# A change to a kernel

A Trainium2 kernel in raw Bass. Each change is traced through the code before it is run; then its result is given, and at the end why.

## The inputs

From the reference program:

~~~python
D_MODEL = 1024
BATCH = 1
SEQ = 512
DEPTH = 2
GRID_W = 64
CTX_LEN = 256
EPS = 1e-6
N_HEADS = 8
N_KV_HEADS = 2
GQA_GROUP = N_HEADS // N_KV_HEADS
HEAD_DIM = 64
AXIS_DIM = HEAD_DIM // 2
ATT_W = N_HEADS * HEAD_DIM
KV_W = N_KV_HEADS * HEAD_DIM
ATT_SCALE = HEAD_DIM ** -0.5
ROPE_THETA = 10000.0
Q_BLOCK = 128
SC_W = 512
CONV_K = 3
HY_W = 512
HY_ORDER = 2
HY_BANDS = 16
HY_EMB = 1 + 2 * HY_BANDS
HY_FH = 64
HY_FAST_DECAY = 0.3
HY_SLOW_DECAY = 1.5
HY_DECAY_TARGET = 1e-2
PEER_HEADS = 8
PEER_NKEYS = 128
PEER_N = PEER_NKEYS * PEER_NKEYS
PEER_DK = 128
PEER_TOPK = 16
PEER_CHUNK = 128
Q0 = 0
K0 = Q0 + ATT_W
V0 = K0 + KV_W
SC0 = V0 + KV_W
HY0 = SC0 + 3 * SC_W
GT0 = HY0 + (HY_ORDER + 1) * HY_W
IN_W = GT0 + 3 * D_MODEL
kernel_name = 'hybrid_attn_conv_hyena_peer_dit'
~~~

The reference program's inputs, by name, type and shape:

~~~text
x: float32 [1, 512, 1024]
c: float32 [1, 1024]
ctx: float32 [1, 256, 1024]
c_ctx: float32 [1024]
w_mod: float32 [2, 1024, 6144]
b_mod: float32 [2, 6144]
g_norm1: float32 [2, 1024]
g_norm2: float32 [2, 1024]
w_in: float32 [2, 1024, 6912]
q_gain: float32 [2, 64]
k_gain: float32 [2, 64]
sc_conv_w: float32 [2, 3, 512]
hy_conv_w: float32 [2, 3, 1536]
hy_conv_b: float32 [2, 1536]
hy_w1: float32 [2, 33, 64]
hy_b1: float32 [2, 64]
hy_f1: float32 [2, 64]
hy_w2: float32 [2, 64, 64]
hy_b2: float32 [2, 64]
hy_f2: float32 [2, 64]
hy_w3: float32 [2, 64, 2048]
hy_decay: float32 [2, 2, 512]
hy_bias: float32 [2, 2, 512]
w_br_att: float32 [2, 512, 1024]
w_br_sc: float32 [2, 512, 1024]
w_br_hy: float32 [2, 512, 1024]
w_out: float32 [2, 1024, 1024]
peer_wq: float32 [2, 1024, 1024]
peer_subkeys: float32 [2, 8, 2, 128, 64]
peer_u: float32 [2, 16384, 1024]
peer_v: float32 [2, 16384, 1024]
g_final: float32 [1024]
~~~

## The kernel

This version passes the check below. Parts that the changes do not touch are left out, as marked.

~~~python
# ... lines 1 to 3 stand in the diff
import concourse.bass as bass
from concourse import mybir
F32 = mybir.dt.float32
F32R = mybir.dt.float32r
U32 = mybir.dt.uint32
I32 = mybir.dt.int32
ALU = mybir.AluOpType
ACT = mybir.ActivationFunctionType
AX = mybir.AxisListType
P = 128
D = 1024
DEPTH = 2
L_LAT, L_CTX = 512, 256
T_ALL = L_LAT + L_CTX
KD = D // P
NT_LAT, NT_CTX = L_LAT // P, L_CTX // P
NT = NT_LAT + NT_CTX
# ... lines 21 to 24 left out
W_BR = 512
KB_BR = W_BR // P
# ... lines 27 to 52 left out
def dft_tables(length):
# ... lines 54 to 59 left out
    parts = [cos, sin, cos.T, sin.T, np.cos(ang), -np.sin(ang)]
# ... lines 61 to 75 left out
    for a, length in ((0, L_LAT), (4, L_CTX)):
# ... lines 77 to 83 left out
class Steps:
    def __init__(self, eng, sem):
        self.eng, self.sem, self.n = eng, sem, 0
# ... lines 87 to 90 left out
    def wait(self, n=None):
        self.eng.wait_ge(self.sem, self.n if n is None else n)
class Phase:
    count = 0
    def __init__(self, nc, gathers=False):
        self.nc, self.sems, self.gathers = nc, [], gathers
        Phase.count += 1
        self.tag = f"p{Phase.count}"
    def sem(self, name):
        s = self.nc.alloc_semaphore(f"{name}_{self.tag}")
        self.sems.append(s)
        return s
    def __enter__(self):
        self.stack = ExitStack()
        self.block = self.stack.enter_context(self.nc.Block(no_gpsimd_drain=self.gathers))
# ... lines 106 to 111 left out
class Chip:
    def __init__(self, nc, ctx, io):
        self.nc, self.io = nc, io
        self.arena_at, self.views = (nc.sbuf_base + 31) // 32 * 32, {}
        self.arena = ctx.enter_context(nc.sbuf_tensor("arena", [P, 204 * 256], F32))
# ... lines 117 to 129 left out
        self.xs = self.at(0, NT, D)
        self.hT = self.own(24, KD, T_ALL)
        self.hT_low = self.rounded(24, KD, T_ALL)
        self.hT_high = self.rounded(176, KD, T_ALL)
    def at(self, kib, *shape):
        n = int(np.prod(shape))
        v = self.arena[:, int(kib * 256):int(kib * 256) + n]
        return self._shaped(v, shape)
# ... lines 138 to 146 left out
    def warm_up(self, ph, pe, times, bank=7):
        warmed = ph.sem("warmed")
        for _ in range(times):
            last = self.nc.tensor.matmul(self.psum[:, bank * 512:bank * 512 + P], self.ident[:], self.ones[:],
                                         start=True, stop=True)
        last.then_inc(warmed, 1)
        pe.wait_ge(warmed, 1)
# ... lines 154 to 160 left out
    def bank(self, b, width=512, parts=P):
        return self.psum[0:parts, b * 512:b * 512 + width]
def phase_load(c):
    nc, io = c.nc, c.io
# ... lines 165 to 168 left out
        def _(sp):
            sp.dma_start(c.cond[:], io["cond"]).then_inc(cond_in, 16)
        @ph.block.gpsimd
        def _(pool):
            nc.gpsimd.memset(c.ident[:], 0.0).then_inc(made, 1)
            pool.wait_ge(made, 1)
            nc.gpsimd.affine_select(out=c.ident[:], in_=c.ident[:], compare_op=ALU.not_equal, fill=1.0,
                                    base=0, pattern=[[-1, P]], channel_multiplier=1).then_inc(made, 1)
        @ph.block.vector
        def _(dve):
            nc.vector.memset(c.ones[:], 1.0).then_inc(made_ones, 1)
        @ph.block.scalar
        def _(act):
            act.wait_ge(cond_in, 16)
            nc.scalar.activation(c.cond[:], c.cond[:], ACT.Silu).then_inc(cond_done, 1)
# ... lines 184 to 187 left out
class SplitRing:
    def __init__(self, c, ph, blocks, at=48, slots=4, ahead=0, high_at=None):
# ... lines 190 to 212 left out
    def split(self, eng, engine=None, blocks=None, done=None):
        nc = self.c.nc
        for n in range(self.ahead, len(self.blocks)) if blocks is None else blocks:
            s, kt = n % self.slots, self.blocks[n][1]
            eng.wait_ge(self.high_ready, n - self.ahead + 1)
            split(nc, engine or nc.gpsimd, self.high[:, s, 0:kt], self.low[:, s, 0:kt],
                  self.raw[:, s, 0:kt]).then_inc(self.ready if done is None else done, 1)
# ... lines 220 to 226 left out
    def parts(self, n):
        return self.high[:, n % self.slots], self.low[:, n % self.slots]
class Mixing:
    def __init__(self, c, apart):
        self.c, self.apart = c, apart
        if apart:
# ... lines 233 to 239 stand in the diff
            self.hidden, self.mlp_at = c.at(124, T), (197, 199, 193, 201, 203, 203.25)
            self.hTc, self.hTc_low, self.hTc_high = (
                c.own(24, KD, L_CTX), c.rounded(24, KD, L_CTX), c.rounded(32, KD, L_CTX))
            self.qT, self.kT, self.vK = c.at(116, PAIRS, T), c.at(124, KV_HEADS, T_ALL), c.at(96, NT, P)
            self.qkv_at = (168, 173, 178, 183, 185, 190, 192.5, 192.75)
# ... lines 245 to 251 stand in the diff
            self.hT, self.hT_low, self.hT_high = c.hT, c.hT_low, c.hT_high
            self.vN, self.x1N, self.x2T = c.at(116, NT, W_BR), c.at(128, NT, W_BR), c.at(140, KB_BR, T)
            self.ysc, self.yhy = c.own(92, KB_BR, T), c.own(104, KB_BR, T)
            self.cgs, self.cx, self.yc = c.at(152, 2, T), c.at(158, 2, T), c.at(164, 2, T)
            self.uu, self.mirror = c.at(170, 2, T), c.at(104, 2, T // 2)
            self.hidden, self.mlp_at = c.at(107, T), (160, 163, 166, 172, 176, 176.25)
# ... lines 258 to 264 stand in the diff
        self.y_low = [c.rounded(at, KB_BR, T) for at in ys_at]
        self.y_high = [c.rounded(at, KB_BR, T) for at in y_high_at]
        self.yT = self.ys[0]
    def h_of(self, t):
        if self.apart and t >= NT_LAT:
# ... lines 270 to 278 stand in the diff
            return self.spectrum(nt, order)[0:2]
        return self.c.at(170, nt, W_BR), self.c.at(178, nt, W_BR)
class Experts:
    SUM_LAG, FETCH = 2, 3
# ... lines 283 to 290 left out
        self.n_all = len(tiles) * self.per_tile
# ... lines 292 to 309 left out
        self.parts = iter(())
    def sem(self, name):
        s = self.c.nc.alloc_semaphore(f"expert_{name}_{Phase.count}")
        self.sems.append(s)
        return s
# ... lines 315 to 322 left out
        for _ in self.topk(dve, 0):
# ... lines 324 to 397 left out
    def wait(self, dve, apart=False):
# ... lines 399 to 509 left out
    def __init__(self, experts=None, first=0, last=0, steps=1):
        self.experts, self.first, self.n, self.steps = experts, first, last - first, steps
    def place(self, s, part=0, parts=1):
        return self.first + self.n * (s * parts + part + 1) // (self.steps * parts)
    def tensor(self, pe, s, part=0, parts=1):
        if self.experts:
            self.experts.sum_up(pe, self.place(s, part, parts))
    def vector(self, dve, s):
        if self.experts:
            self.experts.dot(dve, self.place(s))
    def scalar(self, act, s):
        if self.experts:
            self.experts.weigh(act, self.place(s))
    def gpsimd(self, pool, s):
        if self.experts:
            self.experts.gather(pool, self.place(s))
class FilterMlp:
    def __init__(self, c, ph, layer, width, at):
        self.c, self.layer, self.width = c, layer, width
# ... lines 529 to 535 left out
        io, layer = self.c.io, self.layer
# ... lines 537 to 552 left out
    def vector(self, dve, i):
        c, b = self.c, C_FIL + 2 * i
        dve.wait_ge(self.summed, i + 1)
        at = (2 + (0 if self.width == L_LAT else 2 * i)) * 512
        c.nc.vector.tensor_scalar(self.a[0:FH, i], c.psum[0:FH, at:at + self.width], c.cols[0:FH, b:b + 1],
                                  c.cols[0:FH, b + 1:b + 2], ALU.add, ALU.mult).then_inc(self.shifted, 1)
# ... lines 559 to 582 left out
    def scalar(self, act, i, hidden):
        act.wait_ge(self.reduced, i + 1)
        out = hidden if i else self.h1
        self.c.nc.scalar.activation(out[0:FH, 0:self.width], self.r[0:FH], ACT.Sin).then_inc(self.sined, 1)
def phase_mod(c, layer, lay):
    nc, io = c.nc, c.io
# ... lines 589 to 599 left out
    with Phase(nc) as ph:
# ... lines 601 to 606 left out
        w_split, hi_ready, halves_done, kept, turned, cols_in, cond_split, dve_done = (ph.sem(s) for s in (
# ... lines 608 to 617 left out
        def _(sp):
            sp.dma_start(c.cols[:], io["cols"][layer]).then_inc(cols_in, 16)
            mlp.sync(sp)
            for n in range(2 * chunks):
                if n >= RAW:
                    sp.wait_ge(w_split, n - RAW + 1)
                sp.dma_start(raw[:, n % RAW], io["w_mod"][layer][n]).then_inc(w_landed[n % RAW], 16)
                if n >= RAW and x_loads:
                    sp.dma_start(*x_loads.pop(0)).then_inc(x_in, 16)
            keep_rows(sp)
        @ph.block.scalar
        def _(act):
            def keep(q):
# ... lines 631 to 659 left out
        def _(pool):
            for i in range(2):
                for _ in mlp.gpsimd(pool, i):
                    pass
# ... lines 664 to 727 left out
def phase_mod_beside(c, layer, lay, share, moves):
    nc, io = c.nc, c.io
    HALF = KD // 2
    SLOTS = 3
    n_all = 2 * (6 * D // 512)
# ... lines 733 to 737 left out
    with Phase(nc, gathers=True) as ph:
        mlp = FilterMlp(c, ph, layer, L_LAT, lay.mlp_at)
        w_landed = [ph.sem(f"w_landed{s}") for s in range(SLOTS)]
        low_dve, low_pool, hi_ready, halves_done, kept, turned, cols_in, cond_split, dve_done = (ph.sem(s) for s in (
            "low_by_vector", "low_by_gpsimd", "high_ready", "halves_done", "rows_kept", "rows_turned", "cols_landed",
            "cond_split", "dve_steps"))
        moved = ph.sem("moved")
# ... lines 745 to 752 left out
        def _(sp):
            sp.dma_start(c.cols[:], io["cols"][layer]).then_inc(cols_in, 16)
            mlp.sync(sp)
            for n in range(n_all):
                if n >= SLOTS:
                    sp.wait_ge(halves_done, n - SLOTS + 1)
                sp.dma_start(raw[n % SLOTS], io["w_mod"][layer][n]).then_inc(w_landed[n % SLOTS], 16)
                if n < len(moves):
                    sp.dma_start(*moves[n]).then_inc(moved, 16)
            sp.wait_ge(moved, 16 * len(moves))
            keep_rows(sp)
        @ph.block.scalar
        def _(act):
            def keep(q):
# ... lines 767 to 783 left out
        def _(pool):
            angles = iter(())
            for n in range(n_all):
                if n % 2:
                    pool.wait_ge(hi_ready, n + 1)
                    split(nc, nc.gpsimd, high[n % SLOTS], low[n % SLOTS], raw[n % SLOTS]).then_inc(low_pool, 1)
                if n in (3, 14):
                    angles = mlp.gpsimd(pool, n // 14)
                next(angles, None)
                share.gpsimd(pool, n)
# ... lines 794 to 884 left out
        def _(sp):
            ring.load(sp, None)
        @ph.block.gpsimd
        def _(pool):
            ring.split(pool, blocks=range(4))
        @ph.block.scalar
        def _(act):
            for j, (k, s) in enumerate(jobs):
                act.wait_ge(value, j + 1)
                nc.scalar.activation(c.hT_high[:, k, span[s]], c.hT[:, k, span[s]], ACT.Copy).then_inc(high, 1)
                if j % 2 and j // 2 < 6:
                    ring.round_one(act, j // 2)
# ... lines 897 to 911 left out
        def _(pe):
            for j, (k, s) in enumerate(jobs):
                if j >= 8:
                    pe.wait_ge(value, j - 7)
                for i, t in enumerate(range(NT_LAT) if s == 0 else range(NT_LAT, NT)):
                    last = nc.tensor.transpose(c.psum[:, (j % 8) * 512 + i * P:(j % 8) * 512 + (i + 1) * P],
                                               xn[:, t, k * P:(k + 1) * P], c.ident[:])
                last.then_inc(turned, 1)
def phase_norm1_apart(c, tiles, s, into, xn, junk, ring_of, by_vector, share, moves=()):
# ... lines 921 to 923 left out
    with Phase(nc, gathers=share.experts is not None) as ph:
# ... lines 925 to 927 left out
        turned, high, value, low, moved = (ph.sem(x) for x in (
            "transposed", "high_ready", "value_ready", "low_ready", "moved"))
        @ph.block.sync
        def _(sp):
            ring.load(sp, None)
            for dst, src in moves:
                sp.dma_start(dst, src).then_inc(moved, 16)
            if moves:
                sp.wait_ge(moved, 16 * len(moves))
        @ph.block.gpsimd
        def _(pool):
            share.gpsimd(pool, 0)
            for k in range(KD):
                share.gpsimd(pool, k + 1)
                if 2 <= k < blocks + 2 and k - 2 not in by_vector:
                    ring.split(pool, blocks=(k - 2,))
# ... lines 944 to 978 left out
        def _(pe):
            share.tensor(pe, 0)
            pe.wait_ge(steps, 1 + n_tiles)
            for k in range(KD):
                if k >= 4:
                    pe.wait_ge(value, k - 3)
                for i in range(n_tiles):
                    last = nc.tensor.transpose(c.psum[:, (k % 4) * 512 + i * P:(k % 4) * 512 + (i + 1) * P],
                                               xn[i][:, k * P:(k + 1) * P], c.ident[:])
                last.then_inc(turned, 1)
                share.tensor(pe, k + 1)
def phase_qkv(c, layer, full, lay, moves=()):
    nc, io = c.nc, c.io
    qT, kT, vN = lay.qT, lay.kT, lay.vK
    sizes = ((2, 640), (2, 640), (2, 640), (2, 256), (4, 320), (640,), (2, 16), (2, 16))
    sqb, qn, qr, kd, tmp, gain, ssq, rr = (c.at(at, *size) for at, size in zip(lay.qkv_at, sizes))
    w = c.rounded(72, 6, KD, P), c.rounded(48, 6, KD, P)
    tiles = list(range(NT))
    with Phase(nc) as ph:
# ... lines 998 to 1000 left out
        qk_read, moved = ph.sem("qk_psum_read"), ph.sem("moved")
# ... lines 1002 to 1004 left out
        def _(sp):
            sp.dma_start(gain, io["gains"][layer:layer + 1].to_broadcast([P, 640])).then_inc(gain_in, 16)
            for dst, src in moves:
                sp.dma_start(dst, src).then_inc(moved, 16)
            if moves:
                sp.wait_ge(moved, 16 * len(moves))
        @ph.block.tensor
        def _(pe):
            def project(t):
# ... lines 1014 to 1017 left out
                parts, at = lay.h_of(t)
# ... lines 1019 to 1045 left out
        def _(act):
            def keep(t):
# ... lines 1048 to 1128 left out
def phase_attention(c, layer, full, lay):
    nc = c.nc
    qT, kT, vN, prob, pT, yT = lay.qT, lay.kT, lay.vK, lay.prob, lay.pT, lay.yT
# ... lines 1132 to 1139 left out
    with Phase(nc) as ph:
        scored, maxed, exped, normed, turned, kept, summed, y_kept, steps = (ph.sem(s) for s in (
# ... lines 1142 to 1147 left out
        def _(sp):
            ring.load(sp, None)
        @ph.block.gpsimd
        def _(pool):
            ring.prepare(pool)
# ... lines 1153 to 1213 left out
        def _(act):
            def keep(u):
# ... lines 1216 to 1255 left out
def feature_job(c, w, at, width, kt, rhs, ahead=None, after=None):
# ... lines 1257 to 1269 left out
def phase_conv_branches(c, layer):
    nc, io = c.nc, c.io
    width = T_ALL
    streams = [(0, L_LAT), (L_LAT, L_CTX)]
    nt = width // P
    ysc = c.own(92, KB_BR, T_ALL)
    x2T = c.at(140, KB_BR, T_ALL)
    vN, x1N = c.at(116, NT, W_BR), c.at(128, NT, W_BR)
# ... lines 1278 to 1287 left out
    with Phase(nc) as ph:
        ring = SplitRing(c, ph, conv_blocks(c, layer), ahead=4)
        restored, proj, a_done, cx_ready, sc_done, conv_done, turned, kept, steps = (ph.sem(s) for s in (
# ... lines 1291 to 1302 left out
        def _(sp):
            ring.load(sp, proj)
        def restore(eng, ks):
            for k in ks:
                eng.tensor_tensor(c.hT[:, k], c.hT_low[:, k].bitcast(F32), c.hT_high[:, k].bitcast(F32), ALU.add).then_inc(restored, 1)
        @ph.block.gpsimd
        def _(pool):
            ring.split(pool)
            pool.wait_ge(proj, len(jobs))
            restore(nc.gpsimd, range(5, KD))
        @ph.block.tensor
        def _(pe):
            def turn(m):
                pe.wait_ge(mirrored, len(halves) * (m + 1))
                if m >= 1:
                    pe.wait_ge(kept, m)
# ... lines 1319 to 1325 left out
            for n in range(len(jobs)):
# ... lines 1327 to 1329 left out
                feature_job(c, ring.parts(n), 1024 * (n % SLOTS), width, KD, (c.hT_high, c.hT_low)).then_inc(proj, 1)
# ... lines 1331 to 1337 left out
        def _(act):
            def keep(m):
                kind, j, _ = jobs[turns[m]]
                act.wait_ge(turned, m + 1)
                nc.scalar.activation((vN if kind == 0 else x1N)[:, 0:nt, j * P:(j + 1) * P],
                                     c.psum[:, TB:TB + nt * P].rearrange("p (t q) -> p t q", q=P), ACT.Copy).then_inc(kept, 1)
# ... lines 1344 to 1352 left out
            for n, (kind, j, b) in enumerate(jobs):
# ... lines 1354 to 1358 left out
                elif kind == "xs":
# ... lines 1360 to 1362 left out
                    nc.scalar.activation(yc[:, j % 2, 0:width], cx[:, j % 2, 0:width], ACT.Copy,
                                         scale=cols(C_SCW, 1, j, KB_BR)).then_inc(a_done, 1)
# ... lines 1365 to 1386 left out
        def _(dve):
            st = Steps(dve, steps)
            for n, (kind, j, b) in enumerate(jobs):
# ... lines 1390 to 1401 left out
                elif kind != "cg":
                    out = x2T[:, j] if kind == 2 else uu[:, turns.index(n) % 2]
                    i = kind * KB_BR + j
                    dve.wait_ge(a_done, acts[n])
# ... lines 1406 to 1412 stand in the diff
    vN, x1N, x2 = lay.vN, lay.x1N, lay.x2
    cgs, cx, yc, uu, mirror = lay.cgs, lay.cx, lay.yc, lay.uu, lay.mirror
    jobs = conv_jobs()
    H0 = 3 * KB_BR
    turns = [n for n, x in enumerate(jobs) if x[0] in (0, 1)]
    acts = [sum(x[0] != "bg" for x in jobs[:n + 1]) for n in range(len(jobs))]
    SLOTS, TB = 3, 3 * 512
    AHEAD = 3
    STORE_LAG = 4
    with Phase(nc, gathers=True) as ph:
# ... lines 1423 to 1428 stand in the diff
            return c.cols[:, i:i + 1]
        def psum_read(n):
            kind, j, _ = jobs[n]
            return {"cg": (a_done, acts[n]), "xs": (cx_ready, j + 1), "bg": (sc_done, j + 1)}.get(
                kind, (conv_done, n - H0 + 1))
        def slot(n):
            return c.bank(n % SLOTS)
        @ph.block.sync
        def _(sp):
            def store(n):
                kind, j, _ = jobs[n]
                if kind == "bg":
                    sp.wait_ge(sc_done, j + 1)
                    sp.dma_start(keep_ysc[:, j], yc[:, j % 2]).then_inc(sc_stored[j % 2], 16)
# ... lines 1443 to 1448 stand in the diff
                    sp.dma_start(ring.raw[:, n % AHEAD], ring.blocks[n][0]).then_inc(ring.landed[n % AHEAD], 16)
                if n >= STORE_LAG:
                    store(n - STORE_LAG)
# ... lines 1452 to 1457 stand in the diff
                share.gpsimd(pool, n)
                if AHEAD <= n + AHEAD - 1 < len(jobs):
                    ring.split(pool, blocks=(n + AHEAD - 1,))
        @ph.block.tensor
        def _(pe):
            def turn(m):
                pe.wait_ge(mirrored, m + 1)
                if m >= 1:
                    pe.wait_ge(kept, m)
# ... lines 1467 to 1471 left out
            for n in range(len(jobs)):
# ... lines 1473 to 1475 left out
                feature_job(c, ring.parts(n), 512 * (n % SLOTS), width, KD, (lay.hT_high, lay.hT_low),
                            after=lambda k: share.tensor(pe, n, k, KD)).then_inc(proj, 1)
# ... lines 1478 to 1485 left out
        def _(act):
            def keep(m):
                kind, j, _ = jobs[turns[m]]
                act.wait_ge(turned, m + 1)
                nc.scalar.activation((vN if kind == 0 else x1N)[:, 0:nt, j * P:(j + 1) * P],
                                     c.psum[:, TB:TB + nt * P].rearrange("p (t q) -> p t q", q=P), ACT.Copy).then_inc(kept, 1)
# ... lines 1492 to 1498 left out
            for n, (kind, j, b) in enumerate(jobs):
# ... lines 1500 to 1505 left out
                elif kind == "xs":
# ... lines 1507 to 1509 left out
                    nc.scalar.activation(yc[:, j % 2], cx[:, j % 2], ACT.Copy, scale=cols(C_SCW, 1, j, KB_BR)).then_inc(a_done, 1)
                elif kind != "bg":
# ... lines 1512 to 1516 left out
                    else:
# ... lines 1518 to 1521 left out
                        else:
                            act.wait_ge(sc_done, KB_BR)
# ... lines 1524 to 1562 left out
def dft_views(c, length, at=48):
    nt, half = length // P, length // 2
    first, out = at, {}
    for name, tiles, w in (("cos", nt // 2, length), ("sin", nt // 2, length), ("cos_back", nt, half),
                           ("sin_back", nt, half), ("filter_cos", nt, length), ("filter_sin", nt, length)):
        out[name] = c.at(at, tiles, w)
        at += tiles * w / 256
    out["all"] = c.at(first, int((at - first) * 256))
    return out
def spectrum_jobs(nt):
    return [(w, f) for f in range(nt) for w in ("re", "im")] + [("top", 0)]
def phase_spectrum(c, layer, length, order, lay):
    nc, io = c.nc, c.io
    nt = length // P
    which = 0 if length == L_LAT else 1
# ... lines 1578 to 1587 left out
    with Phase(nc) as ph:
        tab_in, w3_in, dec_in, bias_in, made, abs_d, win_d, hw_d, ab_d, normed, steps, folded, sums, kept = (ph.sem(s) for s in (
# ... lines 1590 to 1592 left out
        def _(sp):
            sp.dma_start(w3[0:FH, :], io["hy_w3"][layer][:, order * 2 * W_BR:(order + 1) * 2 * W_BR]).then_inc(w3_in, 16)
            sp.dma_start(absdec, io["hy_decay"][layer][order:order + 1].to_broadcast([P, W_BR])).then_inc(dec_in, 16)
            sp.dma_start(bias[0:1, :], io["hy_bias"][layer][order:order + 1]).then_inc(bias_in, 16)
            if order == 0:
                sp.dma_start(tab["all"], io[f"dft{length}"]).then_inc(tab_in, 16)
        @ph.block.tensor
        def _(pe):
# ... lines 1601 to 1620 left out
            for n, (what, ft) in enumerate(jobs):
                if n >= 4:
                    pe.wait_ge(kept, n - 3)
                src = 1 if what == "im" else 0
# ... lines 1625 to 1647 left out
        def _(dve):
# ... lines 1649 to 1669 left out
            for n, (what, ft) in enumerate(jobs):
# ... lines 1671 to 1676 left out
                dst = kre_b if what == "top" else (kre if what == "re" else kim)[:, ft]
# ... lines 1678 to 1682 left out
    io = c.io
    return [(c.at(126, 2 * W_BR)[0:FH, :], io["hy_w3"][layer][:, order * 2 * W_BR:(order + 1) * 2 * W_BR]),
            (c.at(130, W_BR), io["hy_decay"][layer][order:order + 1].to_broadcast([P, W_BR]))]
def phase_spectrum_beside(c, layer, order, lay, share, keep):
    nc, io = c.nc, c.io
    nt, length = NT_LAT, L_LAT
# ... lines 1689 to 1691 left out
    KEPT = 4
# ... lines 1693 to 1698 left out
    with Phase(nc, gathers=True) as ph:
        tab_in, next_in, bias_in, made, abs_d, win_d, hw_d, ab_d, normed, steps, folded, sums, kept = (ph.sem(s) for s in (
# ... lines 1701 to 1705 left out
        def _(sp):
# ... lines 1707 to 1713 left out
            for n, (what, ft) in enumerate(jobs):
# ... lines 1715 to 1717 left out
                else:
                    sp.dma_start(keep[:, (nt if what == "im" else 0) + ft], kept_at[:, n % KEPT]).then_inc(stored[n % KEPT], 16)
# ... lines 1720 to 1725 left out
        def _(pe):
# ... lines 1727 to 1746 left out
            for n, (what, ft) in enumerate(jobs):
                if n >= 3:
                    pe.wait_ge(kept, n - 2)
                src = 1 if what == "im" else 0
# ... lines 1751 to 1778 left out
        def _(pool):
            for n in range(nt + len(jobs)):
                share.gpsimd(pool, n)
        @ph.block.vector
        def _(dve):
            st = Steps(dve, steps)
            def fold(t):
# ... lines 1786 to 1794 left out
                nc.vector.scalar_tensor_tensor(out=hw[:, t, W_BR:2 * W_BR], in0=hw[:, t, W_BR:2 * W_BR], scalar=-2.0,
                                               in1=hw[:, t, 0:W_BR], op0=ALU.mult, op1=ALU.add).then_inc(folded, 1)
            for t in range(nt):
# ... lines 1798 to 1800 left out
                nc.vector.tensor_tensor(hw[:, t].rearrange("p (d n) -> p d n", d=2),
                                        c.psum[:, 0:1024].rearrange("p (d n) -> p d n", d=2),
                                        win[:, t].unsqueeze(1).to_broadcast([P, 2, W_BR]), ALU.mult).then_inc(hw_d, 1)
# ... lines 1804 to 1809 left out
            for n, (what, ft) in enumerate(jobs):
                share.vector(dve, nt + n)
                rows, dst = (1, kre_b) if what == "top" else (P, kept_at[:, n % KEPT])
                wf = c.consts[0:rows, 8:9] if ft == 0 else 1.0 / length
                if what != "top" and n >= KEPT:
                    dve.wait_ge(stored[n % KEPT], 16 * (n // KEPT))
                dve.wait_ge(sums, n + 1)
                nc.vector.scalar_tensor_tensor(out=dst[0:rows], in0=c.bank(bank_of[n], 512, rows), scalar=wf, in1=rnorm[0:rows],
                                               op0=ALU.mult, op1=ALU.mult).then_inc(kept, 1)
                if n == 0:
# ... lines 1820 to 1826 stand in the diff
    tab = lay.tables(length)
    kre, kim, kre_b = lay.spectrum(nt, order)
# ... lines 1829 to 1840 stand in the diff
        def back_parts(n):
            if order == 0:
                return c.bank(B0 + 2 * (n % 2)), c.bank(B0 + 1 + 2 * (n % 2))
            bank = c.bank(B0 + n % 4, length)
            return bank[:, 0:half], bank[:, half:length]
        @ph.block.sync
        def _(sp):
            for dst, src in moves:
                sp.dma_start(dst, src).then_inc(moved, 16)
            if moves:
# ... lines 1851 to 1857 stand in the diff
                if f >= 2:
                    pe.wait_ge(read, f - 1)
                for i, (table, src) in enumerate(((tab["cos"], s if even else d), (tab["sin"], d if even else s))):
# ... lines 1861 to 1867 stand in the diff
                    pe.wait_ge(taken, 2 * (n - 1))
                for which, out in enumerate(back_parts(n)):
                    for f in range(nt):
                        y, table = (yre, tab["cos_back"]) if (f < h) == (which == 0) else (yim, tab["sin_back"])
                        if order == 0:
                            x, w = table[:, f, n * P:(n + 1) * P], y[:, f]
# ... lines 1874 to 1884 stand in the diff
                b = back_parts(n)[1]
                nc.scalar.activation(tmp[3 * (n % 2)][:, 0:W_BR if order == 0 else half], b, ACT.Copy).then_inc(b_kept, 1)
        @ph.block.vector
        def _(dve):
            st = Steps(dve, steps)
            nc.vector.tensor_tensor(d, z, image, ALU.subtract).then_inc(paired, 1)
# ... lines 1891 to 1896 stand in the diff
                    dve.wait_ge(prod, f)
                st.do(nc.vector.tensor_tensor(tmp[0], ure, kre[:, f], ALU.mult))
                st.do(nc.vector.tensor_tensor(tmp[1], uim, kim[:, f], ALU.mult))
                st.do(nc.vector.tensor_tensor(tmp[2], ure, kim[:, f], ALU.mult))
                nc.vector.tensor_tensor(tmp[3], uim, kre[:, f] if f else kre_b, ALU.mult).then_inc(read, 1)
                st.wait()
                dve.wait_ge(read, f + 1)
                st.do(nc.vector.tensor_tensor(yre[:, f], tmp[0], tmp[1], ALU.subtract))
# ... lines 1905 to 1912 stand in the diff
                a = back_parts(n)[0]
                b = tmp[3 * (n % 2)][:, 0:width]
                dve.wait_ge(b_kept, n + 1)
                nc.vector.tensor_tensor(tmp[1][:, 0:width], a, b, ALU.add).then_inc(taken, 1)
                nc.vector.tensor_tensor(tmp[2][:, 0:width], a, b, ALU.subtract).then_inc(taken, 1)
                if order == 0:
                    outs = ((z[:, n], x1N[:, t0 + n]), (image[:, n], x1N[:, t0 + h + n]))
# ... lines 1920 to 1922 left out
                for i, (out, gate) in enumerate(outs):
                    dve.wait_ge(taken, 2 * n + 1 + i)
                    nc.vector.tensor_tensor(out, tmp[1 + i][:, 0:width], gate, ALU.mult).then_inc(kept, 1)
# ... lines 1926 to 1930 left out
def phase_merge(c, layer, lay):
    nc, io = c.nc, c.io
    width = lay.tokens
    ys, y_high, y_low = lay.ys, lay.y_high, lay.y_low
    h_high, h_low = (lay.hT_high, lay.hT_low) if lay.apart else (c.rounded(164, KD, T_ALL), c.hT_low)
    mT = c.own(lay.mT_at, KD, width)
    sig, tmp = lay.sig, lay.tmp
    gates = [(br, i) for br in range(3) for i in range(KD)]
    n_all = 2 * len(gates)
    SLOTS = 4
    AHEAD = (0, 2, KD + 2)
    with Phase(nc) as ph:
# ... lines 1943 to 1949 left out
        def _(sp):
            ring.load(sp, proj)
        @ph.block.gpsimd
        def _(pool):
            ring.split(pool)
        @ph.block.tensor
        def _(pe):
            c.warm_up(ph, pe, 14)
            for n in range(n_all):
# ... lines 1959 to 1965 left out
                else:
                    job = feature_job(c, ring.parts(n), 1024 * (n % SLOTS), width, KD, (h_high, h_low),
                                      (lambda k: pe.wait_ge(h_split, k + 1)) if n == 0 and not lay.apart else None)
# ... lines 1969 to 1972 left out
        def _(act):
            def round_y(br):
                if br == 2:
                    act.wait_ge(proj, 2 * KD)
                nc.scalar.activation(y_high[br][:, :, 0:width], ys[br][:, :, 0:width], ACT.Copy).then_inc(y_rounded, 1)
            for k in range(0 if lay.apart else KD):
                nc.scalar.activation(h_high[:, k, 0:width], c.hT[:, k, 0:width], ACT.Copy).then_inc(h_rounded, 1)
# ... lines 1980 to 1990 left out
        def _(dve):
# ... lines 1992 to 1996 left out
            for k in range(0 if lay.apart else KD):
                dve.wait_ge(h_rounded, k + 1)
                split(nc, nc.vector, h_high[:, k, 0:width], h_low[:, k, 0:width], c.hT[:, k, 0:width]).then_inc(h_split, 1)
            for g, (br, i) in enumerate(gates):
# ... lines 2001 to 2006 left out
                dst = tmp[:, g % 2, 0:width] if br else mT[:, i, 0:width]
                nc.vector.tensor_tensor(dst, sig[:, g % 2, 0:width], slot(2 * g + 1), ALU.mult).then_inc(gated, 1)
# ... lines 2009 to 2011 left out
def phase_out(c, layer, full, lay):
    nc, io = c.nc, c.io
    T = lay.tokens
    mT, m_low, m_high = c.own(lay.mT_at, KD, T), c.rounded(lay.mT_at, KD, T), c.rounded(lay.m_high_at, KD, T)
    rows = [c.at(160, D), c.at(164, D)]
    tmp = c.at(152, 2, D)
    nt = NT if full else NT_LAT
# ... lines 2019 to 2029 left out
        def _(sp):
            ring.load(sp, None)
            for s in range(streams):
                sp.dma_start(rows[s], spread_row(c, layer, GT1, s)).then_inc(gate_in[s], 16)
            for s in range(streams):
                sp.dma_start(rows_a[s], spread_row(c, layer, SC2, s)).then_inc(norm_in, 16)
                sp.dma_start(rows_b[s], spread_row(c, layer, SH2, s)).then_inc(norm_in, 16)
            sp.wait_ge(norm_in, 32 * streams)
        @ph.block.gpsimd
        def _(pool):
            ring.split(pool, blocks=(0, 1, 4, 5, 6, 7))
        @ph.block.scalar
        def _(act):
            for k in range(KD):
                nc.scalar.activation(m_high[:, k, 0:width], mT[:, k, 0:width], ACT.Copy).then_inc(m_rounded, 1)
            ring.round_ahead(act, -1, proj)
            for t in range(nt):
                act.wait_ge(steps, t + 1)
                if t >= 2:
                    act.wait_ge(sq, t - 1)
                nc.scalar.activation(junk[:, t % 2], c.xs[:, t], ACT.Square, accum_out=c.stat[:, 0, t:t + 1]).then_inc(sq, 1)
# ... lines 2051 to 2086 left out
def phase_norm2(c, layer, full):
# ... lines 2088 to 2092 left out
    with Phase(nc) as ph:
        gate_in = ph.sem("gate_landed")
        ring = SplitRing(c, ph, query_blocks(c, layer)[:4])
        _, ms, root, steps = norm_sems(ph)
        ready, turned, kept, low = (ph.sem(s) for s in ("h2_ready", "transposed", "high_kept", "low_kept"))
        @ph.block.sync
        def _(sp):
            ring.load(sp, None)
            for s in range(2 if full else 1):
                sp.dma_start(c.at(128 + 4 * s, D), spread_row(c, layer, GT2, s)).then_inc(gate_in, 16)
            sp.wait_ge(gate_in, 32 if full else 16)
        @ph.block.gpsimd
        def _(pool):
            ring.prepare(pool)
# ... lines 2107 to 2109 left out
        def _(act):
            act.wait_ge(ms, 1)
            nc.scalar.activation(c.stat[:, 1, 0:len(tiles)], c.stat[:, 1, 0:len(tiles)], ACT.Sqrt).then_inc(root, 1)
            for t in tiles:
                act.wait_ge(turned, t + 1)
                nc.scalar.activation(high[:, :, t * P:(t + 1) * P], turned_tile(t), ACT.Copy).then_inc(kept, 1)
        @ph.block.vector
        def _(dve):
            def low_part(t):
                dve.wait_ge(kept, t + 1)
# ... lines 2120 to 2133 left out
        def _(pe):
            for t in tiles:
                pe.wait_ge(ready, t + 1)
                if t >= 4:
                    pe.wait_ge(low, t - 3)
                for k in range(KD):
                    last = nc.tensor.transpose(c.psum[:, (t % 4) * 1024 + k * P:(t % 4) * 1024 + (k + 1) * P],
                                               h2N[:, t, k * P:(k + 1) * P], c.ident[:])
                last.then_inc(turned, 1)
def phase_query(c, layer, full, experts):
    nc, io = c.nc, c.io
    width = T_ALL if full else L_LAT
    nt = width // P
# ... lines 2147 to 2153 left out
    with Phase(nc, gathers=True) as ph:
        ring = SplitRing(c, ph, query_blocks(c, layer), ahead=4)
        keys_in, proj, kept, scored, score_kept, pad = (ph.sem(s) for s in (
# ... lines 2157 to 2160 left out
        def _(sp):
            ring.load(sp, proj)
            sp.dma_start(keys, io["keys"][layer]).then_inc(keys_in, 16)
        @ph.block.gpsimd
        def _(pool):
            ring.split(pool)
            pool.wait_ge(proj, PH)
            nc.gpsimd.memset(scores[:, len(units)], 0.0).then_inc(pad, 1)
            experts.start_gpsimd(pool)
        @ph.block.tensor
        def _(pe):
# ... lines 2172 to 2180 left out
            for h in range(PH):
                ring.wait(pe, h)
                if h >= 2:
                    pe.wait_ge(kept, h - 1)
                feature_job(c, ring.parts(h), 1024 * (h % 2), width, KD, (h2_high, c.hT_low)).then_inc(proj, 1)
                if h == GROUP:
                    pe.wait_ge(keys_in, 16)
                    pe.wait_ge(kept, GROUP)
                    score(0)
            pe.wait_ge(kept, PH)
# ... lines 2191 to 2193 left out
        def _(act):
            def keep(g):
# ... lines 2196 to 2199 left out
            for h in range(PH):
                ring.round_ahead(act, h, proj)
                act.wait_ge(proj, h + 1)
                nc.scalar.activation(qTs[h][:, 0:width], c.psum[:, (h % 2) * 1024:(h % 2) * 1024 + width],
                                     ACT.Copy).then_inc(kept, 1)
                if h == GROUP:
                    keep(0)
            experts.start_scalar(act)
            for g in range(1, groups):
                keep(g)
        @ph.block.vector
# ... lines 2211 to 2218 stand in the diff
        @ph.block.tensor
        def _(pe):
            experts.sum_up(pe, last)
        @ph.block.scalar
        def _(act):
            experts.weigh(act, last)
        @ph.block.vector
        def _(dve):
            experts.dot(dve, last)
def phase_final(c, out):
    nc, io = c.nc, c.io
    tiles = list(range(NT_LAT))
    gain, y = c.at(136, D), c.at(140, NT_LAT, D)
    with Phase(nc) as ph:
# ... lines 2233 to 2235 left out
        def _(act):
            act_norm(c, act, tiles, sq, ms, root)
        @ph.block.vector
        def _(dve):
            st = Steps(dve, steps)
            dve_norm(c, dve, st, tiles, sq, ms, root)
            dve.wait_ge(gain_in, 16)
            for t in tiles:
                nc.vector.scalar_tensor_tensor(out=y[:, t], in0=c.xs[:, t], scalar=c.stat[:, 0, t:t + 1], in1=gain,
                                               op0=ALU.mult, op1=ALU.mult).then_inc(ready, 1)
        @ph.block.sync
        def _(sp):
            sp.dma_start(gain, io["g_final"].to_broadcast([P, D])).then_inc(gain_in, 16)
            for t in tiles:
                sp.wait_ge(ready, t + 1)
                sp.dma_start(out[t * P:(t + 1) * P, :], y[:, t]).then_inc(stored, 16)
            sp.wait_ge(stored, 16 * NT_LAT)
def first_stages_beside(c, layer, lay, experts, at):
# ... lines 2254 to 2279 stand in the diff
        c = Chip(nc, ctx, io)
        phase_load(c)
        lay = Mixing(c, apart=False)
        phase_mod(c, 0, lay)
        phase_norm1(c, 0)
        phase_qkv(c, 0, True, lay)
        phase_attention(c, 0, True, lay)
        phase_conv_branches(c, 0)
# ... lines 2288 to 2294 stand in the diff
        experts = Experts(c, 0, range(NT), (4, 0, 4, 0, 4, 4))
        phase_query(c, 0, True, experts)
        latents = NT_LAT * experts.per_tile + 8
        phase_experts(c, experts, latents)
        lay = Mixing(c, apart=True)
        moves = first_stages_beside(c, 1, lay, experts, latents)
        phase_qkv(c, 1, False, lay, moves)
# ... lines 2302 to 2305 left out
        experts = Experts(c, 1, range(NT_LAT), (0, 4, 0, 4))
# ... lines 2307 to 2346 left out
    for length in (L_LAT, L_CTX):
        out[f"dft{length}"] = dft_tables(length)
    for layer in range(n_l):
# ... lines 2350 to 2355 left out
    arrays, io = {}, {}
    for name, a in layouts(inputs).items():
        arrays[f"in_{name}"] = a
        io[name] = nc.dram_tensor(f"in_{name}", a.shape, mybir.dt.from_np(a.dtype), kind="ExternalInput").ap()
# ... lines 2360 to 2364 left out
~~~

## The check

Each version is built for the chip and then run in the instruction-level simulator with its race detector on. The run must end, and the outputs must be finite and agree with the reference within bounds. A version can fail by a data race, a semaphore race, a deadlock, NaN or inf, wrong values, a read of memory that it has not written, or a refusal by the build. The simulator fills memory that was never written with NaN and refuses most reads of bytes that still belong to an earlier tile.

## Change 1, to the kernel above

~~~diff
--- before.py
+++ after.py
@@ -1,3 +1,4 @@
+import itertools
 import math
 from contextlib import ExitStack
 import numpy as np
@@ -233,7 +234,7 @@
             self.tokens = T = L_LAT
             self.streams = [(0, L_LAT)]
             self.hT, self.hT_low, self.hT_high = c.own(136, KD, T), c.rounded(136, KD, T), c.rounded(152, KD, T)
-            self.vN, self.x1N, self.x2T = c.at(0, NT_LAT, W_BR), c.at(8, NT_LAT, W_BR), c.at(120, KB_BR, T)
+            self.vN, self.x1N, self.x2T = c.at(0, NT_LAT, W_BR), c.at(8, NT_LAT, W_BR), c.at(8, KB_BR, T)
             self.x2, self.yhy = c.at(201, T), c.own(193, KB_BR, T)
             self.cgs, self.cx, self.yc = c.at(92, 2, T), c.at(124, 2, T), c.at(128, 2, T)
             self.uu, self.mirror = c.at(92, 2, T), c.at(124, 2, T // 2)
@@ -245,7 +246,7 @@
             self.prob, self.pT, self.soft_at = c.at(168, 4, T_ALL), c.at(48, 2, NT * L_LAT), 180
             ys_at, y_high_at = (80, 40, 193), (24, 32, 24)
             self.mT_at, self.m_high_at, self.sig, self.tmp = 116, 176, c.own(168, 2, T), c.own(172, 2, T)
-            self.conv_tmp, self.differences = (112, 114, 116, 118), 184
+            self.conv_tmp, self.differences = ((189, 191, 193, 195), (152, 154, 156, 158)), (197, 160)
         else:
             self.tokens = T = T_ALL
             self.streams = [(0, L_LAT), (L_LAT, L_CTX)]
@@ -258,7 +259,7 @@
             self.qT, self.kT, self.vK = c.at(116, PAIRS, T), c.at(128, KV_HEADS, T_ALL), c.at(134, NT, P)
             self.qkv_at = (143, 148, 153, 158, 160, 166, 169, 169.5)
             self.prob, self.pT, self.soft_at = c.at(92, 4, T_ALL), c.at(146, 2, NT * L_LAT), 170
-            self.conv_tmp, self.differences = (188, 190, 192, 194), 196
+            self.conv_tmp, self.differences = ((188, 190, 192, 194),) * 2, (196, 196)
             ys_at, y_high_at = (80, 92, 104), (152, 188, 152)
             self.mT_at, self.m_high_at, self.sig, self.tmp = 116, 168, c.own(140, 2, T), c.own(146, 2, T)
         self.ys = [c.own(at, KB_BR, T) for at in ys_at]
@@ -270,9 +271,9 @@
             return (self.hTc_high, self.hTc_low), slice((t - NT_LAT) * P, (t - NT_LAT + 1) * P)
         return (self.hT_high, self.hT_low), slice(t * P, (t + 1) * P)
     def tables(self, length):
-        return dft_views(self.c, length, at=168 if self.apart else 48)
+        return dft_views(self.c, length, at=80 if self.apart else 48)
     def spectrum(self, nt, order):
-        at = ((96, 104, 189), (16, 128, 201))[order] if self.apart else (152, 160, 168)
+        at = ((152, 160, 201), (168, 124, 96))[order] if self.apart else (152, 160, 168)
         return [self.c.at(x, *shape) for x, shape in zip(at, ((nt, W_BR), (nt, W_BR), (W_BR,)))]
     def products(self, nt, order):
         if self.apart:
@@ -1406,7 +1407,7 @@
                     dwconv(c, st, out, slot(n), streams, cols(C_HYW, 0, i, 3 * KB_BR), cols(C_HYW, 2, i, 3 * KB_BR), conv_done)
             dve.wait_ge(proj, len(jobs))
             restore(nc.vector, range(5))
-def phase_conv_beside(c, layer, lay, share, keep_ysc, keep_x2):
+def phase_conv_beside(c, layer, lay, share, keep_ysc, keep_x2, keep):
     nc = c.nc
     width, nt, half = L_LAT, NT_LAT, L_LAT // 2
     streams = [(0, L_LAT)]
@@ -1423,6 +1424,7 @@
         ring = SplitRing(c, ph, conv_blocks(c, layer), at=80, slots=AHEAD, ahead=AHEAD, high_at=189)
         proj, a_done, cx_ready, sc_done, conv_done, turned, kept, steps, mirrored = (ph.sem(s) for s in (
             "projected", "act_done", "cx_ready", "sc_done", "conv_done", "transposed", "turned_kept", "dve_steps", "mirrored"))
+        kept_high = ph.sem("rounded_tokens_stored")
         sc_stored, x2_stored = [ph.sem(f"sc_stored{i}") for i in range(2)], ph.sem("x2_stored")
         def cols(base, tap, tile, tiles):
             i = base + tap * tiles + tile
@@ -1443,6 +1445,7 @@
                 elif kind == 2:
                     sp.wait_ge(conv_done, n - H0 + 1)
                     sp.dma_start(keep_x2[:, j], x2).then_inc(x2_stored, 16)
+            sp.dma_start(*keep).then_inc(kept_high, 16)
             for n in range(AHEAD, len(jobs) + STORE_LAG):
                 if n < len(jobs):
                     sp.wait_ge(proj, n - AHEAD + 1)
@@ -1452,6 +1455,7 @@
             for i in range(2):
                 sp.wait_ge(sc_stored[i], 16 * KB_BR // 2)
             sp.wait_ge(x2_stored, 16 * KB_BR)
+            sp.wait_ge(kept_high, 16)
         @ph.block.gpsimd
         def _(pool):
             for n in range(len(jobs)):
@@ -1820,7 +1824,7 @@
                     dve.wait_ge(kept, 1)
                     nc.vector.tensor_copy(kre_b, dst).then_inc(copied, 1)
                     dve.wait_ge(copied, 1)
-def phase_long_conv(c, length, order, lay, moves=()):
+def phase_long_conv(c, length, order, lay, share, moves=()):
     nc = c.nc
     nt, h, half = length // P, length // P // 2, length // 2
     t0 = 0 if length == L_LAT else NT_LAT
@@ -1829,12 +1833,12 @@
     vN, x1N, x2T = lay.vN, lay.x1N, lay.x2T
     yhy = lay.yhy
     yre, yim = lay.products(nt, order)
-    tmp = [c.at(x, W_BR) for x in lay.conv_tmp]
-    z, image, d = vN[:, t0:t0 + h], vN[:, t0 + h:t0 + nt], c.at(lay.differences, h, W_BR)
+    tmp = [c.at(x, W_BR) for x in lay.conv_tmp[order]]
+    z, image, d = vN[:, t0:t0 + h], vN[:, t0 + h:t0 + nt], c.at(lay.differences[order], h, W_BR)
     s = z
     n_back = h if order == 0 else KB_BR
     B0 = 0 if lay.apart else 4
-    with Phase(nc) as ph:
+    with Phase(nc, gathers=share.experts is not None) as ph:
         b_kept, paired, spec, read, prod, steps, back, taken, kept, moved = (ph.sem(x) for x in (
             "b_kept", "pairs_ready", "spectrum_ready", "spectrum_read", "product_ready", "dve_steps", "back_summed",
             "back_taken", "back_kept", "moved"))
@@ -1851,7 +1855,8 @@
                 sp.wait_ge(moved, 16 * len(moves))
         @ph.block.tensor
         def _(pe):
-            c.warm_up(ph, pe, 4, bank=3)
+            if not lay.apart:
+                c.warm_up(ph, pe, 4, bank=3)
             pe.wait_ge(paired, 2)
             for f in range(nt):
                 even = f < h
@@ -1861,7 +1866,9 @@
                     for t in range(h):
                         last = nc.tensor.matmul(c.bank(2 * (f % 2) + i), table[:, t, f * P:(f + 1) * P], src[:, t],
                                                 start=(t == 0), stop=(t == h - 1))
+                        share.tensor(pe, f, i * h + t, 2 * h + 1)
                 last.then_inc(spec, 1)
+                share.tensor(pe, f)
             pe.wait_ge(prod, nt)
             for n in range(n_back):
                 if order == 0 and n >= 2:
@@ -1874,11 +1881,20 @@
                         else:
                             x, w = y[:, f, n * P:(n + 1) * P], table[:, f, :]
                         last = nc.tensor.matmul(out, x, w, start=(f == 0), stop=(f == nt - 1))
+                        share.tensor(pe, nt + n, which * nt + f, 2 * nt + 1)
                 last.then_inc(back, 1)
+                share.tensor(pe, nt + n)
+        @ph.block.gpsimd
+        def _(pool):
+            for n in range(nt + n_back):
+                share.gpsimd(pool, n)
         @ph.block.scalar
         def _(act):
+            for f in range(nt):
+                share.scalar(act, f)
             act.wait_ge(prod, nt)
             for n in range(n_back):
+                share.scalar(act, nt + n)
                 act.wait_ge(back, n + 1)
                 if n >= 2:
                     act.wait_ge(taken, 2 * (n - 1))
@@ -1891,6 +1907,7 @@
             dve.wait_ge(paired, 1)
             nc.vector.tensor_tensor(s, z, image, ALU.add).then_inc(paired, 1)
             for f in range(nt):
+                share.vector(dve, f)
                 ure, uim = c.bank(2 * (f % 2)), c.bank(2 * (f % 2) + 1)
                 dve.wait_ge(spec, f + 1)
                 if f:
@@ -1905,8 +1922,11 @@
                 nc.vector.tensor_tensor(yim[:, f], tmp[2], tmp[3], ALU.add).then_inc(prod, 1)
             dve.wait_ge(prod, nt)
             lo = t0 * P
+            if order == 1 and moves:
+                dve.wait_ge(moved, 16 * len(moves))
             for n in range(n_back):
                 width = W_BR if order == 0 else half
+                share.vector(dve, nt + n)
                 dve.wait_ge(back, n + 1)
                 if n:
                     dve.wait_ge(kept, 2 * n)
@@ -2211,8 +2231,15 @@
         def _(dve):
             dve.wait_ge(score_kept, 1)
             experts.start_vector(dve)
-def phase_experts(c, experts, last):
+def phase_experts(c, experts, last, moves=()):
     with Phase(c.nc, gathers=last < experts.n_all) as ph:
+        if moves:
+            moved = ph.sem("moved")
+            @ph.block.sync
+            def _(sp):
+                for dst, src in moves:
+                    sp.dma_start(dst, src).then_inc(moved, 16)
+                sp.wait_ge(moved, 16 * len(moves))
         @ph.block.gpsimd
         def _(pool):
             experts.gather(pool, last)
@@ -2254,26 +2281,28 @@
     nc, io = c.nc, c.io
     keep_x = nc.dram_tensor("keep_x", (P, NT_LAT, D), F32).ap()
     keep_ysc, keep_x2 = (nc.dram_tensor(f"keep_{x}", (P, KB_BR, L_LAT), F32).ap() for x in ("ysc", "x2"))
+    keep_h = nc.dram_tensor("keep_h", (P, KD, L_LAT), F32).ap()
     spectra = [nc.dram_tensor(f"keep_spectrum{i}", (P, 2 * NT_LAT + 1, W_BR), F32).ap() for i in range(2)]
-    x_lat = c.xs[:, 0:NT_LAT]
-    marks = [at, at + 46, at + 96, at + 146, at + 158, experts.n_all]
+    x_lat, h_high = c.xs[:, 0:NT_LAT], lay.hT_high.bitcast(F32)
+    marks = list(itertools.accumulate((at, 36, 40, 40, 10, 74, 10, 18)))
     shares = [Share(experts, a, b, n) for a, b, n in zip(marks, marks[1:], (24, 13, 13, KD + 1, 24))]
+    def parts(order):
+        kept = spectra[order]
+        return list(zip(lay.spectrum(NT_LAT, order), (kept[:, 0:NT_LAT], kept[:, NT_LAT:2 * NT_LAT], kept[:, 2 * NT_LAT])))
     phase_mod_beside(c, layer, lay, shares[0], [(keep_x, x_lat)] + filter_weights(c, layer, 0))
     for order in range(2):
         phase_spectrum_beside(c, layer, order, lay, shares[1 + order], spectra[order])
     phase_norm1_apart(c, range(NT_LAT), 0, (lay.hT, lay.hT_low, lay.hT_high), [c.xs[:, t] for t in range(NT_LAT)],
                       [c.at(at, D) for at in (124, 128)],
                       lambda ph: SplitRing(c, ph, conv_blocks(c, layer)[:3], at=80, slots=3, high_at=189), (), shares[3])
-    phase_conv_beside(c, layer, lay, shares[4], keep_ysc, keep_x2)
+    phase_conv_beside(c, layer, lay, shares[4], keep_ysc, keep_x2, (keep_h, h_high))
+    phase_experts(c, experts, marks[6], [(c.at(80, 4096), io[f"dft{L_LAT}"][:, 0:4096])] + parts(0))
+    phase_long_conv(c, L_LAT, 0, lay, Share(experts, marks[6], marks[7], NT_LAT + NT_LAT // 2), parts(1))
+    phase_long_conv(c, L_LAT, 1, lay, Share(experts, marks[7], experts.n_all, NT_LAT + KB_BR), [(lay.x2T, keep_x2)])
     experts.free()
-    def parts(order):
-        kept = spectra[order]
-        return list(zip(lay.spectrum(NT_LAT, order), (kept[:, 0:NT_LAT], kept[:, NT_LAT:2 * NT_LAT], kept[:, 2 * NT_LAT])))
     phase_norm1_apart(c, range(NT_LAT, NT), 1, (lay.hTc, lay.hTc_low, lay.hTc_high), [c.xs[:, t] for t in range(NT_LAT, NT)],
                       [c.at(at, D) for at in (112, 116)], lambda ph: qkv_ring(c, ph, layer), (4, 5), Share(),
-                      parts(0) + [(c.at(168, 4096), io[f"dft{L_LAT}"][:, 0:4096])])
-    phase_long_conv(c, L_LAT, 0, lay, parts(1) + [(lay.x2T, keep_x2), (lay.ys[1], keep_ysc)])
-    phase_long_conv(c, L_LAT, 1, lay)
+                      [(h_high, keep_h), (lay.ys[1], keep_ysc)])
     return [(x_lat, keep_x)]
 def build(nc, io, out):
     with ExitStack() as ctx:
@@ -2288,7 +2317,7 @@
         for length in (L_LAT, L_CTX):
             for order in range(2):
                 phase_spectrum(c, 0, length, order, lay)
-                phase_long_conv(c, length, order, lay)
+                phase_long_conv(c, length, order, lay, Share())
         phase_merge(c, 0, lay)
         phase_out(c, 0, True, lay)
         phase_norm2(c, 0, True)
~~~

### Trace

1. Hunks in order.
- `import itertools`.
- Apart layout: `x2T` 120→8; `conv_tmp` and `differences` become pairs per order; the joined layout repeats its old values.
- `tables` at 80; `spectrum` at (152,160,201) and (168,124,96).
- `phase_conv_beside`: a DMA of `keep` on semaphore `kept_high`.
- `phase_long_conv`: takes `share`; Phase may have `gathers`; apart warm-up removed; share calls on PE, Pool, ACT, DVE; a DVE wait on `moved` for order 1.
- `phase_experts`: optional moves on SP.
- `first_stages_beside`: new marks, `keep_h`, both long convolutions before `experts.free()`, context norm last, restoring `h_high` and `ys[1]`.
- `build`: passes `Share()`.

2. Marks. `accumulate((at, 36, 40, 40, 10, 74, 10, 18))` gives at, +36, +76, +116, +126, +200, +210, +228: eight entries, indices 0 to 7. The zip takes five ranges, ending at +200. `phase_experts` goes to +210, order 0 to +228, order 1 to `n_all`. Remaining work is `n_all - at = 2*per_tile - 8`. With 8 heads times top 16 it would be 248, leaving 20. The definition of `per_tile` is left out, but the old last mark +158 with 90 following fits the same total. The ranges join without a gap.

3. Steps of the shares. Order 0 passes `NT_LAT + NT_LAT // 2` = 6 and runs nt 4 + n_back 2. Order 1 passes 4 + 4 = 8 and runs 4 + 4. In PE step f, parts 0..3 of 5, then `share.tensor(pe, f)` reaches the full place. In the back part, indices 0..7 of 9, then full. Places never fall, and the final place is first+n. `last` still names the convolution matmul when `last.then_inc(spec, 1)` is attached, because the share call does not assign it.

4. Can the engines wait in a circle? At f=0 PE waits `paired` 2; DVE gives both before `share.vector(dve, 0)`. DVE then does dots to place(0), needing gathers, whose slots need sums. PE sums within step 0 without needing DVE's `read`; ACT weighs place(0) at once. At f=2 PE waits `read` 1, from DVE step 0, whose dots need place(0) only, and PE has already summed to place(1). At f=3 it is `read` 2 against place(2) summed. At `pe.wait_ge(prod, nt)` PE has summed place(3), and DVE's last spectrum dots need no more. Nothing is held there.

5. Back part. Order 1, n=0: ACT weighs place(4), DVE dots place(4), both before waiting `back` 1. n=2: ACT has weighed place(6) and waits `taken` 2, which DVE gives in n=0, after `b_kept` 1 from ACT's n=0. n=3: PE has no `taken` wait in order 1, so its sums run to `n_all` freely once weights exist; ACT weighs them before `back` 4. Even if `dot` to `n_all` waits for the last sums, PE reaches them. In order 0 n_back is 2, so `if order == 0 and n >= 2` never holds. No cycle appears in printed lines; the internals of Experts are left out.

6. PSUM. Spectrum outputs use banks 2*(f%2)+i = 0..3. Back outputs with B0=0 use 0..3. `phase_conv_beside` already runs beside experts with slots 0,1,2 and TB at bank 3, so sums must live in 4 to 7. Interleaved sums therefore do not clear these banks' bits, since the Trainium skill's PSUM page limits the zero region to the matmul's own bank. The back banks are first written after `prod` reaches nt, after every read. In order 1 the two halves share a bank, but the groups run one after the other, and DVE waits `b_kept` before touching the bank that ACT read. Removing the warm-up removes its own semaphore wait with it; no other wait refers to it.

7. SBUF in order 0, in KiB: vN 0-8, x1N 8-16, tables 80-96 (cos 4, sin 4, cos_back 4, sin_back 4 = 4096 floats, exactly what is loaded), kre 152-160, kim 160-168, kre_b 201-203, tmp 189-197, d 197-201. hT_low 136-152 is untouched. `hT_high` at 152-168 is overwritten by `parts(0)` in `phase_experts`. Was it saved? `sp.dma_start(*keep).then_inc(kept_high, 16)` starts SP's section of the previous phase and `sp.wait_ge(kept_high, 16)` ends it. The ring's high parts at 189-201 and `x2` at 201 are finished by then. Saved before overwritten.

8. During order 0, SP loads `parts(1)` to 168-176, 124-132 and 96-98. Tables end at 96 as loaded, mirror and hidden (124) are done. Do live expert buffers occupy 168-176 or 96-98? The buffers' addresses are left out, so this rests open. 124-132 was used by `cx` and `yc` beside live experts, hence free.

9. Order 1: kre 168-176, kim 124-132, kre_b 96-98, tmp 152-160, d 160-164, yhy 193-201, tables still 80-96. Products: the printed end returns `self.spectrum(nt, order)[0:2]` for one branch; if apart, yre is kre. Row f is read by products 0..3 before `yre[:, f]` is written after `dve.wait_ge(read, f + 1)`, and kre_b is separate. `x2T` at 8-16 covers x1N, read last in order 0 before the phase boundary. SP loads it in order 1, and `dve.wait_ge(moved, 16 * len(moves))` = 16 stands before the gate reads. One DMA only on that semaphore, so 16 means landed.

10. Order 0 does not make DVE wait for its own moves: are they read? They are order 1's spectrum, and SP waits 48 before the block ends. Tables and `parts(0)`, four DMAs, are waited at 64 in `phase_experts`.

11. Context norm, now last. It reads xs tiles 4 and 5 at 16-24. The new spectrum avoids 16, where order 1 used to sit, so they survive. hTc goes to 24-40, after `experts.free()`. `junk` is 112-120. Restores go to 152-168 and ys[1] 40-48; nothing printed in that phase uses these, and hT_high stayed in 152-168 through it before. The qkv ring placement is left out; `phase_qkv` reads w at 48-96, which matches tables being dead by now. `(x_lat, keep_x)` writes 0-16 later, in qkv, after vN and x2T are done.

12. The restored `h_high` is `lay.hT_high.bitcast(F32)`. Is the DMA legal? The DMA page says a float32r destination always casts and casts are GpSimd only; with the bitcast both sides are F32, so SP may issue it. Matmuls later read it as F32R with bytes written by a DMA. The values are already rounded, so the numbers hold. Whether the build insists on a rounding producer, the Trainium skill does not say, and `rounded` is left out. This stays the main refusal risk.

13. Layer 0 passes `Share()`: experts is None, so every share call returns without evaluating place, and `gathers` is False. The Pool block is empty. `conv_tmp[order]` and `differences[order]` give old addresses. New names `keep_h` and `moved` are unique per phase.

14. Weighing. No certain fault appears. The riskiest new access is the overwrite of 152-168 with its later restore, closed by `sp.wait_ge(kept_high, 16)` and the restoring phase's wait on 32. Remaining doubts are unseen expert addresses against 168-176 and 96-98 (wrong values or a race), then a build check on the float32r restore. The forecast is a pass.

Verdict before the run: it passes the check (chance of passing: 72 in 100).

### Result

The version passed the check. It also gave the right result on a Trainium2 chip.

## Why change 1 passed

A near version failed with a data race:

~~~text
RaceCondition: Single-core race (core 0)
READ(arena) without proper synchronization with prior op WRITE(arena) that updates moved_p27 to 16, but this READ only waited on moved_p27 >= 0 since its last clear or decrement (104 increments before that are not counted). The prior op is SDMA packets on HWDGE queue of SP (qSPDynamicHW) engines 0,1,2,3,4,5,6,7,8,9,10,11,12,13,14,15 (#249 on engine 0).
Prior Instruction I-29695 :  SP DMACopy out=[dt.float32@arena_set+2048:[[52224, 128], [1, 2048]]] in=[dt.float32@keep_x2_set:[[2048, 128], [1, 2048]]] queue=qSPDynamicHW mode=Copy oob_is_err=True cce_op=AluOpType.bypass single_packet=False ant_dge_precooked=True  update:S[moved_p27]+=16
[cut]
~~~

From that version to this one:

~~~diff
--- before.py
+++ after.py
@@ -1923,4 +1923,6 @@
             dve.wait_ge(prod, nt)
             lo = t0 * P
+            if order == 1 and moves:
+                dve.wait_ge(moved, 16 * len(moves))
             for n in range(n_back):
                 width = W_BR if order == 0 else half
~~~

The easiest place to break is the load of `x2T`. Change 1 moves `x2T` to `c.at(8, KB_BR, T)`, the bytes of `x1N`, so it can be loaded only after order 0 has finished with its gates. It becomes the move `[(lay.x2T, keep_x2)]` of the order 1 convolution, the same phase in which it is needed. SP's own `sp.wait_ge(moved, 16 * len(moves))` holds back SP alone, not VectorE.

What orders the read is `if order == 1 and moves:` with `dve.wait_ge(moved, 16 * len(moves))`, which is 16 for one DMA. The near version lacks those two lines. Its message names a DMA from `keep_x2_set` to `arena_set+2048`; 2048 floats are 8 KiB, exactly `x2T`. The read "only waited on moved_p27 >= 0". The reading instruction is cut from the message; likely it is VectorE's gate multiply, whose order 1 line is left out.

The rule comes from the message and the Trainium skill's DMA page: only the full completion count means that the data has landed. Order 0 needs no such wait on VectorE: its moves are order 1's spectrum, and SP waits for 48 within that phase. Layer 0 passes no moves.

The trace in hindsight. The forecast was right. Step 9 decided it: it saw that `x2T` covers `x1N`, that SP loads it in order 1, and that the wait for 16 stands before the gate reads. Step 14 named the save and restore of 152-168 as the riskiest access; the near run broke at `x2T` instead. Step 8 left the expert addresses open, step 6 inferred banks 4 to 7, and steps 4 and 5 rested on unseen Experts code; the pass settles these for the simulator. Step 12's doubt about the build and the float32r restore is settled by the build, and the separate chip run gave the right result.

To carry over. When a buffer moves onto bytes still in use and its load therefore shifts into the phase that reads it, check that the reading engine is held until the DMA's full count, by its own wait or by a wait on an engine that has waited for it; a wait on the issuing engine that the reader never learns of is not enough.
